# A change to a kernel

A Trainium2 kernel in raw Bass. Each change is traced through the code before it is run; then its result is given, and at the end why.

## The inputs

From the reference program:

~~~python
D_MODEL = 1024
BATCH = 1
SEQ = 512
DEPTH = 1
CHUNK = 64
GMLP_BLOCK = 128
GMLP_GROUPS = 8
GMLP_WIDTH = D_MODEL
GMLP_GROUP_WIDTH = GMLP_WIDTH // GMLP_GROUPS
HEAD_DIM = 64
N_HEADS = D_MODEL // HEAD_DIM
N_KV_HEADS = 4
WINDOW = 128
WINDOW_CHUNKS = WINDOW // CHUNK
ATTN_WIDTH = N_HEADS * HEAD_DIM
KV_WIDTH = N_KV_HEADS * HEAD_DIM
IN_SPLITS = (GMLP_WIDTH, GMLP_WIDTH, ATTN_WIDTH, KV_WIDTH, KV_WIDTH, D_MODEL, D_MODEL)
IN_WIDTH = sum(IN_SPLITS)
N_GROUPS = 4
EXPERTS_PER_GROUP = 8
N_EXPERTS = N_GROUPS * EXPERTS_PER_GROUP
TOP_K = 2
D_EXPERT = D_MODEL // 2
EPS = 1e-6
NEG_INF = -1e30
kernel_name = "hybrid_gmlp_swa_hmoe_block"
_drawn_inputs = setup_inputs
def setup_inputs(seed: int = 0) -> dict:
    key = jax.random.key(seed)
    ks = jax.random.split(key, 24)
    f32 = jnp.float32
    L = DEPTH
    def nrm(k, shape, scale):
        return jax.random.normal(k, shape, f32) * scale
    return {
        "x": nrm(ks[0], (BATCH, SEQ, D_MODEL), 1.0),
        "norm_mix_g": 1.0 + nrm(ks[1], (L, D_MODEL), 0.02),
        "w_in": nrm(ks[2], (L, D_MODEL, IN_WIDTH), D_MODEL ** -0.5),
        "gate_bias": nrm(ks[3], (L, 2 * D_MODEL), 0.1),
        "gmlp_ln_g": 1.0 + nrm(ks[4], (L, GMLP_WIDTH), 0.02),
        "gmlp_ln_b": nrm(ks[5], (L, GMLP_WIDTH), 0.02),
        "gmlp_w_s": nrm(ks[6], (L, GMLP_GROUPS, GMLP_BLOCK, GMLP_BLOCK), 0.5 * GMLP_BLOCK ** -0.5),
        "gmlp_b_s": 1.0 + nrm(ks[7], (L, GMLP_GROUPS, GMLP_BLOCK), 0.1),
        "attn_sinks": nrm(ks[8], (L, N_HEADS), 0.5),
        "w_branch_a": nrm(ks[9], (L, GMLP_WIDTH, D_MODEL), GMLP_WIDTH ** -0.5),
        "w_branch_b": nrm(ks[10], (L, ATTN_WIDTH, D_MODEL), ATTN_WIDTH ** -0.5),
        "w_out": nrm(ks[11], (L, D_MODEL, D_MODEL), D_MODEL ** -0.5),
        "norm_ffn_g": 1.0 + nrm(ks[12], (L, D_MODEL), 0.02),
        "w_router_group": nrm(ks[13], (L, D_MODEL, N_GROUPS), D_MODEL ** -0.5),
        "b_router_group": nrm(ks[14], (L, N_GROUPS), 0.01),
        "w_router_expert": nrm(ks[15], (L, D_MODEL, N_EXPERTS), D_MODEL ** -0.5),
        "b_router_expert": nrm(ks[16], (L, N_EXPERTS), 0.01),
        "w_gate": nrm(ks[17], (L, N_EXPERTS, D_MODEL, D_EXPERT), D_MODEL ** -0.5),
        "w_up": nrm(ks[18], (L, N_EXPERTS, D_MODEL, D_EXPERT), D_MODEL ** -0.5),
        "w_down": nrm(ks[19], (L, N_EXPERTS, D_EXPERT, D_MODEL), D_EXPERT ** -0.5),
        "norm_final_g": 1.0 + nrm(ks[20], (D_MODEL,), 0.02),
    }
def setup_inputs(seed=0):
    import zlib
    import numpy as np
    out = dict(_drawn_inputs(seed))
    spreads = {}
    factors = {'gmlp_ln_g': 3.913,
     'gmlp_ln_b': 4.912,
     'attn_sinks': 3.509,
     'b_router_group': 4.166,
     'b_router_expert': 3.314,
     'norm_final_g': 2.95}
    for name, (base, spread) in spreads.items():
        noise = np.random.default_rng([zlib.crc32(name.encode()), seed]).standard_normal(out[name].shape)
        drawn = base * np.exp(spread * noise) if base else spread * noise
        out[name] = __import__('jax').numpy.asarray(drawn.astype(out[name].dtype))
    for name, factor in factors.items():
        out[name] = (out[name] * factor).astype(out[name].dtype)
    return out
~~~

## The kernel

This version passes the check below. Parts that the changes do not touch are left out, as marked.

~~~python
from collections import namedtuple
from contextlib import ExitStack
import numpy as np
import concourse.bass as bass
from concourse import mybir
F32 = mybir.dt.float32
F32R = mybir.dt.float32r
BF16 = mybir.dt.bfloat16
F16 = mybir.dt.float16
I32 = mybir.dt.int32
ALU = mybir.AluOpType
ACT = mybir.ActivationFunctionType
AX = mybir.AxisListType
P = 128
# ... lines 15 to 19 left out
def build_block(nc, x, norm_mix_g, w_in, gate_bias, gmlp_ln_g, gmlp_ln_b, gmlp_w_s, gmlp_b_s,
# ... lines 21 to 31 left out
    REP = H // KVH
# ... lines 33 to 36 left out
    DE = w_gate.shape[3]
    FT = DE // P
# ... lines 39 to 54 left out
    LAST = ITERS - 1
# ... lines 56 to 63 left out
    assert GROUPS == KT == 8 and TT == 4 and KVH == 4 and REP == 4 and HD == ROWS == 64 and FT == 4
    base = -(-nc.sbuf_base // 64) * 64
    def at(name, shape, dt, kb):
        return nc.alloc_sbuf_tensor_at(name, shape, dt, offset=base + int(kb * KB))
# ... lines 68 to 101 left out
    ident = at("ident", [P, P], F32, 218)
# ... lines 103 to 105 left out
    gate_tail = at("gate_tail", [P, 2 * DE], F32, 214)
    gate_sixth = at("gate_sixth", [P, DE], F32, 196)
    gate_fifth = at("gate_fifth", [P, DE], F32, 209.5)
    ninth = at("ninth", [P, 8 * DE], F32, 112)
    gate_rest = at("gate_rest", [P, 2 * DE], F32, 200)
    first_down = [at(f"first_down{half}", [P, 4 * DE], F32, kb) for half, kb in enumerate((24, 136))]
    hn = at("hn", [P, TT, KT, P], F32, 96)
    hn_lo = at("hn_lo", [P, TT, KT, P], F32R, 96)
    hn_hi = at("hn_hi", [P, TT, KT, P], F32R, 112)
    h_high = at("h_high", [P, 2, 512], F32R, 112)
    h_low = at("h_low", [P, 2, 512], F32R, 116)
    ident_r = at("ident_r", [P, P], F32R, 120)
    hg = at("hg", [P, TT, KT, P], F32, 128)
    hgT = [at(f"hgT{j}", [P, KT, 2 * P], F32, 144 + 8 * j) for j in range(2)]
    packT = at("packT", [P, 2, KT, P], F32, 128)
    rows = at("rows", [P, KT * P], F32, 132)
    y_hi = at("y_hi", [P, D], F32R, 136)
    y_lo = at("y_lo", [P, D], F32R, 140)
    h_tok = at("h_tok", [P, TT, D], F32, 176)
    ffn_g = at("ffn_g", [P, D], F32, 192)
    w_router = at("w_router", [P, KT, NR], F32, 196)
    squares = at("squares", [P, 512], F32, 216)
    logits = at("logits", [P, TT, NR], F32, 198)
    b_router = at("b_router", [P, NR], F32, 198.5625)
    onehot = at("onehot", [P, TT, 2 * P], F32R, 192)
    onehotT = [at(f"onehotT{b}", [P, SEQ], F32R, kb) for b, kb in enumerate((196, 206))]
    silu_g = at("silu_g", [P, DE], F32, 200)
    actT = at("actT", [P, FT, P], F32, 200)
    act_rows = at("act_rows", [P, FT, P], F32, 202)
    sort_cmp = at("sort_cmp", [P, SORTED, SORTED], BF16, 194)
    order_cmp = at("order_cmp", [1, SORTED, SORTED], BF16, 194)
    weight_b = at("weight_b", [P, 2 * P], F32, 205)
    row_iota = at("row_iota", [P, 2 * P], F32, 213)
    weight_a = at("weight_a", [P, TT, 2 * P], F32, 214)
    final_g = at("final_g", [P, D], F32, 208)
    result = at("result", [P, TT, D], F32, 32)
    square_of = at("square_of", [P, 8, 512], F32, 0)
    taken = [0]
    def col(n):
        taken[0] += n
        assert taken[0] <= 220
        return small[:, taken[0] - n:taken[0]]
    mix_g, gate_b, ffn_gT, final_gT, sinks = col(KT), col(2 * KT), col(KT), col(KT), col(2 * REP)
    mean_sq, rstd, root_work = col(TT), col(TT), col(TT)
    ln_stats, ln_mv = col(TT * 12), col(TT * 2)
    neg_max, sink_e, denom = ([col(REP) for _ in range(2)] for _ in range(3))
    eps_col, x_root = col(1), col(TT)
    w_first, w_second, row_both = col(TT), col(TT), col(2 * TT)
    row_first, row_second = row_both[:, 0:TT], row_both[:, TT:2 * TT]
    row_weight = [col(1) for _ in range(2)]
    half_sq = ln_stats[:, 0:2 * TT]
    room = [208.0]
    def temp(name, shape, dt=F32):
        n = int(np.prod(shape[1:])) * (2 if dt == BF16 else 4) / KB
        room[0] += n
        assert room[0] <= 213
# ... lines 162 to 193 left out
    with ctx:
# ... lines 195 to 197 left out
        bank = low_banks + [by_side[:, side, :] for side in range(2)] + high_banks
        def sem(name):
            return ctx.enter_context(nc.semaphore(name))
        WIDE, TALL = 4, 8
# ... lines 202 to 284 left out
        Line = namedtuple("Line", "row_step onehot_ready pack_done pack_a pack_b gate_done up_done silu_ready rows_ready "
                          "rows_turned actT_ready y_left down_done y_hi_ready y_lo_ready weights_turned "
                          "row_weight_ready onehotT_ready spread_done h_added")
        main = Line(*(sem(name) for name in Line._fields))
# ... lines 289 to 296 left out
        tokens_summed, row_token_ready, rows_landed = (sem(n) for n in ("tokens_summed", "row_token_ready", "rows_landed"))
        rows_left, rows_right, left_turned, right_turned = (
            sem(n) for n in ("rows_left", "rows_right", "left_turned", "right_turned"))
        ordered, spare_loaded = sem("ordered"), sem("spare_loaded")
        gate_half_done, up_half_done, down_half_done = (sem(f"{name}_half_done") for name in ("gate", "up", "down"))
        last_loaded = [sem(f"last_loaded{c}") for c in range(4)]
        def wait_unit_used(eng, c):
            if c < Q:
                if c % 2 == 0:
                    eng.wait_ge(half_used, c // 2 + 1)
                else:
                    eng.wait_ge(act_tile_done, 4 * (c // 2 + 1))
            elif c < GA:
                eng.wait_ge(act_tile_done, 8 + 2 * (c - Q + 1))
            elif c < WO:
                if (c - GA) % 2 == 0:
                    eng.wait_ge(act_tile_done, 28 + (c - GA) + 2)
                else:
                    eng.wait_ge(dve_tile_done, (c - GA) + 1)
            elif c % 2 == 0:
                eng.wait_ge(half_used, 3 + (c - WO) // 2)
            else:
                eng.wait_ge(dve_tile_done, 16 + 4 * ((c - WO) // 2 + 1))
        PACK_BANKS = (2, 3, 7, 4)
        def packs_done(line, g):
# ... lines 322 to 327 stand in the diff
        def experts_of(i):
            return 4 if i in QUAD_ROUNDS else 2
        steps = [(i, m, a) for i in range(ITERS) for m in range(3) for a in range(experts_of(i) // 2)]
        step_at = {key: k for k, key in enumerate(steps)}
        STEPS_DONE = len(steps)
        LAST_STEPS = (STEPS_DONE - 2, STEPS_DONE - 1)
        FINAL_TOKENS = ((0, 1), (1, 2), (2, 4))
        LAST_PARTS = ((0, 2, 0, 2), (2, 4, 0, 1), (2, 3, 1, 2), (3, 4, 1, 2))
        assert STEPS_DONE % 4 == 0
        NINTH_FROM, NINTH_TO = 4, 9
        FIRST_LOADED = (96, 32, 32, 48)
        GATE_PARTS = ((0, 2), (2, 4), (4, 6))
        UP_PARTS = ((0, 2), (2, 4), (4, 8))
        Slot = namedtuple("Slot", "loaded count tiles")
        def slot_of(k):
            return k if k < NINTH_FROM else (k - 1) % 4
        def home(k, s):
            if (k, s) in ((NINTH_FROM, 1), (NINTH_TO, 0)):
                return ninth
            if NINTH_FROM < k < NINTH_TO:
                return R[(2 * k + s - 1) % 8]
            return R[0] if k == NINTH_FROM else R[1] if k == NINTH_TO else R[2 * slot_of(k) + s]
        LOADED = {k: slot_loaded[k] for k in range(4)}
        LOADED |= {4: up_ahead, 5: down_ahead, 6: slot_loaded[0], 7: slot_loaded[2], 8: slot_loaded[3], 9: up_ahead}
        LOADED |= {k: slot_loaded[slot_of(k)] for k in range(10, STEPS_DONE)}
        COUNT = dict(enumerate(FIRST_LOADED)) | {4: 48, 5: 16 * (1 + len(GATE_PARTS) + len(UP_PARTS)), 6: 16 * (len(UP_PARTS) + 3), 7: 64, 8: 64, 9: 64, 10: 64, 11: 64}
        def slots_of(i, m):
            ks = [step_at[i, m, a] for a in range(experts_of(i) // 2)]
            return [Slot(LOADED[k], sum(COUNT.get(q, 32) for q in range(k + 1) if LOADED[q] is LOADED[k]),
# ... lines 357 to 365 left out
        def _(sp):
# ... lines 367 to 413 left out
            sp.dma_start(hn_rows[0:1, :].rearrange("o (a n) -> (o a) n", n=HD), ident[HD:HD + D // HD, 0:HD]).then_inc(hn_stored, 16)
# ... lines 415 to 457 left out
            DONE = (main.gate_done, main.up_done, main.down_done)
# ... lines 459 to 482 left out
            sp.wait_ge(main.down_done, 1)
# ... lines 484 to 498 left out
            sp.wait_ge(main.down_done, 2)
# ... lines 500 to 510 left out
            for i in range(OVER_AT, ITERS):
# ... lines 512 to 515 left out
                for m, w in enumerate((w_gate, w_up, w_down)):
                    for a in range(n_e // 2):
# ... lines 518 to 525 left out
                        for part, (c0, c1, n0, n1) in enumerate(LAST_PARTS):
                            for s in range(4):
                                sp.dma_start(home(LAST_STEPS[s // 2], s % 2)[:, :]
                                             .rearrange("p (a c n) -> p a c n", a=1, c=FT)[:, :, c0:c1, n0 * 512:n1 * 512],
# ... lines 530 to 538 left out
        def _(pool):
            pool.memset(ident[:, :], 0.0).then_inc(ident_made, 1)
            pool.wait_ge(ident_made, 1)
            pool.affine_select(out=ident[:, :], in_=ident[:, :], compare_op=ALU.not_equal, fill=1.0, base=0,
# ... lines 543 to 588 left out
        def _(pe):
            def idle_products(n):
                for _ in range(n):
                    pe.matmul(bank[3][:, 0:P], ident[:, :], ident[:, :], start=True, stop=True)
            def turn_x(pair):
                for t in (2 * pair, 2 * pair + 1):
                    pe.wait_ge(x_normed, t + 1)
                    for k in range(WIDE):
                        at_col = k // 2 * 2 * P + t % 2 * P
                        mm = pe.transpose(bank[4 + 2 * pair + k % 2][:, at_col:at_col + P], xn_tok[:, t, k * P:(k + 1) * P], ident[:, :])
# ... lines 599 to 605 left out
            pe.transpose(bank[0][:, 0:5 * KT], vec_rows[:, :], ident[0:5 * KT, 0:5 * KT]).then_inc(vecs_psum, 1)
# ... lines 607 to 612 left out
            def wide_unit(c, kh, xT_hi, xT_lo, done, before_last=None):
# ... lines 614 to 616 left out
                for t in range(TT):
# ... lines 618 to 623 left out
                    for k in range(WIDE):
# ... lines 625 to 633 left out
                        first, last = (kh == 0 and k == 0), (kh == 1 and k == WIDE - 1)
                        pe.matmul(dst, xT_hi[:, kk, ts], w_h[:, k, :], start=first, stop=False)
                        pe.matmul(dst, xT_hi[:, kk, ts], w_l[:, k, :], start=False, stop=False)
                        mm = pe.matmul(dst, xT_lo[:, kk, ts], w_h[:, k, :], start=False, stop=last)
# ... lines 638 to 641 left out
            def first_unit():
# ... lines 643 to 645 left out
                def turn_upper(k):
                    for t in range(TT):
                        mm = pe.transpose(bank[4 + k][:, t * P:(t + 1) * P], xn_tok[:, t, (WIDE + k) * P:(WIDE + k + 1) * P],
                                          ident[:, :])
# ... lines 650 to 685 left out
            def attention_slot(s):
# ... lines 687 to 714 left out
                if 2 <= s < STEPS + 2:
# ... lines 716 to 720 left out
                    for r in range(REP):
                        mm = pe.transpose(bank[5 + s % 2][0:P if n else HD, r * P:(r + 1) * P], probs[s % 2][:, r, keys], ident[:, :])
                    mm.then_inc(turned, 1)
            for c in range(ZV, Q):
# ... lines 725 to 728 left out
                if c == 1:
                    pe.wait_ge(consts_loaded, 16 * 6)
                    for g in range(GROUPS):
                        mm = pe.transpose(bank[6 + g // 4][:, (g % 4) * P:(g % 4 + 1) * P], ws_nat[:, g, :], ident[:, :])
# ... lines 733 to 736 left out
            for c in range(ZU, GA):
                for m in range(2):
                    g = 2 * (c - ZU) + m
                    act_tile(c, m, 20 + g)
                    if g == 0:
                        pe.wait_ge(wsT_ready, 1)
                        pe.wait_ge(act_tile_read, 20)
                        for j in range(2):
                            for t in range(TT):
                                mm = pe.transpose(bank[6 + j][:, t * P:(t + 1) * P], vaT[:, j, t * P:(t + 1) * P], ident[:, :])
                        mm.then_inc(va_psum, 1)
                        for j in range(2):
                            for t in range(TT - 1):
                                mm = pe.transpose(bank[4 + j][:, t * P:(t + 1) * P],
                                                  vaT[:, j, t * P + HD:(t + 1) * P + HD], ident[:, :])
# ... lines 752 to 782 left out
            def turn_h(t):
# ... lines 784 to 787 left out
                for c in range(KT):
                    mm = pe.transpose(bank[4 + 2 * (t % 2) + c // 4][:, (c % 4) * P:(c % 4 + 1) * P],
                                      h_tok[:, t, c * P:(c + 1) * P], ident[:, :])
# ... lines 791 to 813 left out
            def keep_warm(n):
                for _ in range(n):
                    pe.matmul(bank[4][:, :], ident[:, :], h_tok[:, 0, 0:512], start=True, stop=True)
# ... lines 817 to 837 left out
            def turn_fetched(r, n, b):
                pe.wait_ge(rows_landed, 16 * r)
                for c in range(4 * n, 4 * n + 4):
                    mm = pe.transpose(bank[b][:, c % 4 * P:(c % 4 + 1) * P], rows[:, c * P:(c + 1) * P], ident[:, :])
# ... lines 842 to 849 left out
            def gather_rows(line, g):
                pe.wait_ge(line.onehot_ready, g)
                for c in range(KT):
                    for t in range(TT):
                        for part in (hn_hi, hn_lo):
                            mm = pe.matmul(bank[PACK_BANKS[c // 2]][:, (c % 2) * 2 * P:(c % 2 + 1) * 2 * P],
                                           part[:, t, c, :], onehot[:, t, :],
                                           start=(t == 0 and part is hn_hi), stop=(t == TT - 1 and part is hn_lo))
                    if c % 2 == 1:
                        mm.then_inc(line.pack_done, 1)
            def gather_half(n):
                for part in (hn_hi, hn_lo):
                    for t in range(TT):
                        mm = pe.matmul(bank[2 + n][:, :], onehot[:, t, P:2 * P],
                                       part[:, t, 4 * n:4 * n + 4, :].rearrange("p c q -> p (c q)"),
                                       start=(part is hn_hi and t == 0), stop=(part is hn_lo and t == TT - 1))
                mm.then_inc(main.pack_done, 1)
            def turn_gathered(n):
                pe.wait_ge((rows_left, rows_right)[n], 1)
                for c in range(4 * n, 4 * n + 4):
                    mm = pe.transpose(bank[2 + n][:, c % 4 * P:(c % 4 + 1) * P], rows[:, c * P:(c + 1) * P], ident[:, :])
                mm.then_inc((left_turned, right_turned)[n], 1)
            def project(line, slots, side, dst, done, packed=None, half_done=None, part_of=None, gathered=None, halves=(4,)):
                for slot in slots:
                    pe.wait_ge(slot.loaded, slot.count)
                n_e = 2 * len(slots)
                w = P // n_e
                for c in range(KT):
                    if gathered is not None and c % 4 == 0:
                        pe.wait_ge(line.pack_b if c else line.pack_a, gathered)
                    if packed is not None and c % 2 == 0:
                        pe.wait_ge(line.pack_b if c // 2 % 2 else line.pack_a, packed + c // 4)
                    for s in range(n_e):
                        mm = pe.matmul(dst[s * w:(s + 1) * w, :], packT[:, side, c, s * w:(s + 1) * w],
                                       part_of(s, c) if part_of else slots[s // 2].tiles[s % 2][:, c * DE:(c + 1) * DE],
                                       start=(c == 0), stop=(c == KT - 1))
                    if half_done is not None and c + 1 in halves:
                        mm.then_inc(half_done, 1)
                mm.then_inc(done, 1)
            def first_gate_part(s, c):
                if s == 0:
                    tile, c0 = (first_gate, 0) if c < 4 else (gate_fifth, 4) if c == 4 else (gate_sixth, 5) if c == 5 else (gate_tail, 6)
                else:
                    tile, c0 = (R[1], 0) if c < 6 else (gate_rest, 6)
                return tile[:, (c - c0) * DE:(c - c0 + 1) * DE]
            def turn_weights(line, odd):
                for t in range(TT):
# ... lines 897 to 908 stand in the diff
                w = P // n_e
                dones = line.y_left, line.down_done
                if half_done is not None:
                    if i == 0:
                        pe.wait_ge(spare_loaded, 16)
# ... lines 914 to 919 stand in the diff
                                if i == s == 0:
                                    w_s = first_down[c // 2][:, c % 2 * D:(c % 2 + 1) * D]
                                mm = pe.matmul(bank[5 + n][s * w:(s + 1) * w, :], actT[:, c, s * w:(s + 1) * w],
                                               w_s[:, n * 512:(n + 1) * 512],
                                               start=(c == 0), stop=(c == FT - 1))
                            if c == FT - 1:
                                mm.then_inc(dones[n], 1)
                        if c == FT // 2 - 1:
                            mm.then_inc(half_done, 1)
                    return
                for n, done in enumerate(dones):
                    if added is not None:
                        pe.wait_ge(line.h_added, added + n)
                    for c in range(FT):
                        for s in range(n_e):
                            mm = pe.matmul(bank[5 + n][s * w:(s + 1) * w, :], actT[:, c, s * w:(s + 1) * w],
                                           slots[s // 2].tiles[s % 2][:, c * D + n * 512:c * D + (n + 1) * 512],
                                           start=(c == 0), stop=(c == FT - 1))
                    mm.then_inc(done, 1)
            def project_last_down(slots, part):
                pe.wait_ge(last_loaded[part], 64)
                w = P // 4
                c0, c1, n0, n1 = LAST_PARTS[part]
                for c in range(c0, c1):
                    for n, done in ((0, main.y_left), (1, main.down_done))[n0:n1]:
                        for s in range(4):
                            mm = pe.matmul(bank[5 + n][s * w:(s + 1) * w, :], actT[:, c, s * w:(s + 1) * w],
                                           slots[s // 2].tiles[s % 2][:, c * D + n * 512:c * D + (n + 1) * 512],
                                           start=(c == 0), stop=(c == FT - 1))
                        if c == FT - 1:
                            mm.then_inc(done, 1)
# ... lines 951 to 961 left out
            def start_final(j):
                n, t, b = FINAL[j]
                pe.matmul(bank[b][:, :], ident[:, :], h_tok[:, t, n * 512:(n + 1) * 512], start=True, stop=False)
# ... lines 965 to 976 left out
            def fill(n, b=3):
                pe.matmul(bank[b][:, 0:n], ident[:, :], h_tok[:, 0, 0:n], start=True, stop=True)
            for _ in range(3):
                fill(256, 4)
            pe.wait_ge(hn_ready, TT)
            gather_first(0)
            number_rows(1, 1)
            gather_first(1)
            def run_round(i):
                odd = i % 2
                side = odd if i > 2 else 0
                if i >= 2 and i != OVER_AT:
                    pe.wait_ge(main.h_added, 8 * (i - 1))
                project(main, slots_of(i, 0), side, bank[0], main.gate_done, packed=None if odd or i < 4 else i + 1,
                        half_done=gate_half_done if i < 3 else None, part_of=None if i else first_gate_part,
                        gathered=i + 1 if i < 4 else None, halves=[c1 for _, c1 in GATE_PARTS] if i == 0 else (4,))
                if i == OVER_AT:
                    pe.wait_ge(main.h_added, 8 * i)
                if i:
                    turn_weights(main, odd)
                if i == 1:
                    number_rows(2, 2)
                project(main, slots_of(i, 1), side, bank[1], main.up_done, half_done=up_half_done if i < 2 else None,
                        halves=[c1 for _, c1 in UP_PARTS[:-1]] if i == 0 else (2, 4))
                if i == 0:
                    pe.wait_ge(first_weights, 1)
                    turn_weights(main, odd)
                if i == 1:
                    pe.wait_ge(row_token_ready, 2)
# ... lines 1006 to 1016 stand in the diff
                    pe.wait_ge(main.onehotT_ready, i + 1)
                    spread(main, i - 1, 1, 1 - odd)
                if i == 0:
                    pe.wait_ge(ranks_read, 1)
                project_down(main, slots_of(i, 2), i, 8 * (i - 1) + 3 if i else None, None if i > 1 else down_half_done)
                if i == 1:
                    pe.wait_ge(main.h_added, 8 * i)
                    for n in range(2):
                        turn_fetched(2, n, 2 + n)
                if i == 2:
                    pe.wait_ge(main.h_added, 8 * i)
                    pe.wait_ge(main.onehot_ready, 1)
                    pe.wait_ge(hn_lo_ready, TT)
                    for n in range(2):
                        gather_half(n)
                    for n in range(2):
                        turn_gathered(n)
                elif odd and i > 1:
                    pe.wait_ge(main.h_added, 8 * i)
                    gather_rows(main, i // 2 + 1)
            def finish():
                last, odd = LAST, LAST % 2
                pe.wait_ge(main.h_added, 8 * (last - 1))
                project(main, slots_of(last, 0), odd, bank[0], main.gate_done, packed=None if odd else last + 1)
                turn_weights(main, odd)
                for k in range(KT):
                    mm = pe.matmul(bank[1 if k < 4 else 4][:, (k % 4) * P:(k % 4 + 1) * P],
                                   final_gT[:, k:k + 1].to_broadcast([P, P]), ident[:, :], start=True, stop=True)
                mm.then_inc(final_g_psum, 1)
                spread(main, last - 1, 0, 1 - odd)
                pe.wait_ge(final_g_ready, 2)
                pe.wait_ge(main.silu_ready, last + 1)
                pe.wait_ge(main.onehotT_ready, last + 1)
                spread(main, last - 1, 1, 1 - odd)
                pe.wait_ge(main.h_added, 8 * last)
                for j in (0, 1, 2, 4):
                    start_final(j)
# ... lines 1054 to 1060 stand in the diff
                start_final(5)
                project_last_down(slots_of(last, 2), 1)
                project_last_down(slots_of(last, 2), 2)
                pe.wait_ge(main.y_hi_ready, 2 * last + 1)
                for j in range(4):
                    high_final(j)
                pe.wait_ge(main.y_lo_ready, 2 * last + 1)
                low_final(0)
                low_final(1)
                project_last_down(slots_of(last, 2), 3)
                low_final(2)
                low_final(3)
                start_split(6)
                pe.wait_ge(main.y_hi_ready, 2 * last + 2)
                for j in range(4, 7):
                    high_final(j)
                pe.wait_ge(main.y_lo_ready, 2 * last + 2)
                for j in range(4, 7):
                    low_final(j)
                start_split(7)
                high_final(7)
                low_final(7)
            def run_overflow():
                pe.wait_ge(main.h_added, 8 * OVER_AT)
                with pe.Fori(0, OV_PAIRS // 4) as j:
                    for q in range(4):
# ... lines 1087 to 1092 left out
                        turn_rows(over, o)
# ... lines 1094 to 1118 left out
        def _(act):
# ... lines 1120 to 1125 left out
            def split_hi(c):
# ... lines 1127 to 1129 left out
                act.activation(whi[c % 2][:, :], raw[c % 2][:, :], ACT.Copy).then_inc(hi_split, 1)
# ... lines 1131 to 1138 left out
            def attention_slot(s):
                if 2 <= s < STEPS + 2:
# ... lines 1141 to 1145 left out
                    act.activation(probsT[s % 2][keys, :, :], bank[5 + s % 2][keys, :].rearrange("k (r q) -> k r q", r=REP),
                                   ACT.Copy).then_inc(probsT_ready, 1)
# ... lines 1148 to 1164 left out
            def first_high(k):
                cols = slice(k * 512, (k + 1) * 512)
                act.wait_ge(first_loaded[k], 16)
                act.activation(whi[0][:, cols], raw[0][:, cols], ACT.Copy).then_inc(first_hi if k < WIDE - 1 else hi_split, 1)
            def high_x(pair, k):
# ... lines 1170 to 1172 left out
                act.activation(xnT_hi[:, k, pair * 2 * P:(pair + 1) * 2 * P],
                               bank[4 + 2 * pair + k % 2][:, k // 2 * 2 * P:(k // 2 + 1) * 2 * P], ACT.Copy,
# ... lines 1175 to 1191 left out
            for k in range(WIDE, KT):
                act.wait_ge(xnT_psum, k - 1)
                act.activation(xnT_hi[:, k, :], bank[k][:, :], ACT.Copy, scale=mix_g[:, k:k + 1]).then_inc(xhi_ready, 1)
# ... lines 1195 to 1202 left out
            for c in range(Q, ZU):
                start_unit(c)
                for m in range(2):
# ... lines 1206 to 1209 left out
                    if 8 <= j < 10:
                        act.activation(kT[:, j - 8, :], bank[j % 2][:, :], ACT.Copy).then_inc(act_tile_read, 1)
                    else:
                        dst = qT[:, j, :] if j < 8 else vaT[:, j - 10, :]
                        act.activation(dst, bank[j % 2][:, :], ACT.Copy).then_inc(act_tile_read, 1)
# ... lines 1215 to 1248 left out
            def copy_hgT(t, half):
                act.wait_ge(hgT_psum, t + 1)
                act.activation(hgT[t // 2][:, 4 * half:4 * half + 4, (t % 2) * P:(t % 2 + 1) * P],
                               bank[4 + 2 * (t % 2) + half][:, :].rearrange("p (c q) -> p c q", c=4),
                               ACT.Copy).then_inc(hgT_c if half else hgT_a, 1)
# ... lines 1254 to 1257 left out
            def scale_h(t):
                act.wait_ge(rstd_ready, t // 2 + 1)
                act.wait_ge(hg_ready, TT + t + 1)
                act.activation(hn[:, t, :, :], hg[:, t, :, :], ACT.Copy, scale=rstd[:, t:t + 1]).then_inc(hn_ready, 1)
            def high_h(t):
                act.activation(hn_hi[:, t, :, :], hn[:, t, :, :], ACT.Copy).then_inc(hn_hi_ready, 1)
# ... lines 1264 to 1271 left out
            copy_hgT(3, 1)
            scale_h(2)
            scale_h(3)
            act.wait_ge(route_sub, 1)
            act.activation(gexp[:, :, :], gexp[:, :, :], ACT.Exp).then_inc(route_exp, 1)
            act.wait_ge(route_sub, 2)
            act.activation(r4[5], r4[5], ACT.Exp).then_inc(route_exp, 1)
            def copy_pack(line, g):
                for c in (0, 4):
                    act.wait_ge(line.pack_done, packs_done(line, g) + c // 2 + 1)
                    act.activation(packT[:, :, c:c + 2, :].rearrange("p o c q -> p c o q"),
                                   bank[PACK_BANKS[c // 2]][:, :].rearrange("p (c o q) -> p c o q", c=2, o=2),
                                   ACT.Copy).then_inc(line.pack_a, 1)
            def copy_rows(n):
                act.wait_ge(main.pack_done, n + 1)
                act.activation(rows[:, n * 512:(n + 1) * 512], bank[2 + n][:, :], ACT.Copy).then_inc((rows_left, rows_right)[n], 1)
            def copy_turned(r, n, b):
                act.wait_ge((left_turned, right_turned)[n], r + 1)
                if 0 < r < 3:
                    act.wait_ge(main.up_done, r)
                act.activation(packT[:, r // 3, 4 * n:4 * n + 4, :], bank[b][:, :].rearrange("p (c q) -> p c q", c=4),
                               ACT.Copy).then_inc((main.pack_a, main.pack_b)[n], 1)
            def silu_rows(line, i):
                act.wait_ge(line.gate_done, i + 1)
                act.activation(silu_g[:, :], bank[0][:, :], ACT.Silu).then_inc(line.silu_ready, 1)
            def expert_pair(line, i, odd):
# ... lines 1298 to 1304 stand in the diff
                act.wait_ge((line.y_left, line.down_done)[n], i + 1)
                act.activation(y_hi[:, n * 512:(n + 1) * 512], bank[5 + n][:, :], ACT.Copy,
                               scale=row_weight[odd]).then_inc(line.y_hi_ready, 1)
            def turn_and_scale(line, i, odd):
                copy_actT(line, i)
                scale_rows(line, i, odd)
            def scale_rows(line, i, odd):
                act.wait_ge(line.row_weight_ready, i + 1)
                for n in range(2):
                    high_y(line, i, odd, n)
            copy_turned(0, 0, 2)
            for i in range(LAST):
                if i == OVER_AT:
                    n_over = act.value_load(ov_count[0:1, 0:1], min_val=0, max_val=OV_TILES)
                    with act.If(n_over > 0):
                        with act.Fori(0, OV_PAIRS // 2) as g:
                            copy_pack(over, g)
                            for odd in range(2):
                                expert_pair(over, 2 * g + odd, odd)
                        copy_pack(over, OV_PAIRS // 2)
                if i > 2:
                    expert_pair(main, i, i % 2)
                    if i % 2:
                        copy_pack(main, i // 2 + 1)
# ... lines 1329 to 1340 stand in the diff
                    high_h(2)
                    high_h(3)
                scale_rows(main, i, i % 2)
                if i == 2:
                    for n in range(2):
                        copy_rows(n)
                    for n in range(2):
                        copy_turned(3, n, 2 + n)
            act.wait_ge(main.gate_done, LAST + 1)
            act.activation(silu_g[:, :], bank[0][:, :], ACT.Silu).then_inc(main.silu_ready, 1)
            act.wait_ge(final_g_psum, 1)
            for n in range(2):
                act.activation(final_g[:, n * 512:(n + 1) * 512], bank[1 + 3 * n][:, :], ACT.Copy).then_inc(final_g_ready, 1)
            act.activation(x_root[:, 0:1], eps_col, ACT.Sqrt)
            act.wait_ge(main.h_added, 8 * LAST)
            act.activation(ident_r[:, :], ident[:, :], ACT.Copy)
            for j in range(2):
                act.activation(h_high[:, j, :], h_tok[:, 2 + j, 512:1024], ACT.Copy).then_inc(hn_hi_ready, 1)
            copy_actT(main, LAST)
            act.wait_ge(main.row_weight_ready, LAST + 1)
            high_y(main, LAST, LAST % 2, 0)
            def square_y(j):
                n, t, b = FINAL[j]
                act.wait_ge(last_spread, j + 1)
                act.activation(square_of[:, j, :], bank[b][:, :], ACT.Square, scale=float(D) ** -0.5,
# ... lines 1366 to 1370 left out
            def scale_y(j):
                n, t, b = FINAL[j]
                half = result[:, t, n * 512:(n + 1) * 512]
                act.activation(half, half, ACT.Copy, scale=rstd[:, t:t + 1]).then_inc(result_high, 1)
# ... lines 1375 to 1393 left out
        def _(dve):
# ... lines 1395 to 1416 left out
            def make_alibi():
# ... lines 1418 to 1422 left out
                for h in range(H):
                    pair, side, rr = h // (2 * REP), h // REP % 2, h % 2
                    half = slice(h % REP // 2 * HD, (h % REP // 2 + 1) * HD)
                    last = dve.tensor_scalar(alibi[half, pair * REP + 2 * side + rr, :], dist[half, :], -slopes[h], None, ALU.mult)
                last.then_inc(alibi_ready, 1)
                then(dve.tensor_scalar(gate_b, gate_b, 0.5, None, ALU.mult))
            def layernorm_stats():
                dve.wait_ge(consts_loaded, 16 * 6)
                for t in range(TT):
                    dve.wait_ge(act_tile_read, 4 + t + 1)
                    for n in range(2):
                        last = dve.bn_stats(ln_stats[:, t * 12 + n * 6:t * 12 + (n + 1) * 6],
                                            v_tok[:, t, n * 512:(n + 1) * 512])
                    then(last)
# ... lines 1437 to 1525 left out
            for c in range(ZV, Q):
# ... lines 1527 to 1530 left out
                if c == 1:
                    dve.wait_ge(wsT_psum, 1)
                    for g4 in range(2):
                        last = dve.tensor_copy(wsT[:, 4 * g4:4 * g4 + 4, :],
                                               bank[6 + g4][:, :].rearrange("p (g i) -> p g i", g=4))
                    then(last)
# ... lines 1537 to 1543 left out
            for c in range(ZU, GA):
                for m in range(2):
# ... lines 1546 to 1548 left out
                    if g == 0:
                        dve.wait_ge(va_psum, 1)
                        for j in range(2):
                            last = dve.tensor_copy(va_even[:, :, j * P:(j + 1) * P],
                                                   bank[6 + j][:, :].rearrange("p (t c) -> p t c", t=TT))
                        last.then_inc(va_ready, 1)
                        dve.wait_ge(va_psum, 2)
                        for j in range(2):
                            last = dve.tensor_copy(va_odd[:, :, j * P:(j + 1) * P],
                                                   bank[4 + j][:, 0:(TT - 1) * P].rearrange("p (t c) -> p t c", t=TT - 1))
                        last.then_inc(va_ready, 1)
# ... lines 1560 to 1783 left out
            def final_rows():
# ... lines 1785 to 1795 left out
                for first, jump in ROW_JUMPS:
                    if jump:
                        then(dve.tensor_scalar(delta[:, rest], place[:, rest], float(first), float(jump), ALU.is_ge, ALU.mult))
                        then(dve.tensor_tensor(base_row[:, rest], base_row[:, rest], delta[:, rest], ALU.add))
                then(dve.tensor_scalar(scan_b[:, :], expert_iota[:, :], SPACED, None, ALU.mult))
                then(dve.tensor_tensor(scan_a[:, :], scan_b[:, :], cap[:, :], ALU.add))
                then(dve.tensor_tensor(beyond[:, :, :], rank[:, :, :], wide_e(scan_a), ALU.is_ge))
                then(dve.tensor_tensor(rank[:, :, :], rank[:, :, :], wide_e(scan_b), ALU.subtract))
                then(dve.tensor_tensor(count[:, :], count[:, :], cap[:, :], ALU.subtract))
                then(dve.tensor_tensor(over_end[:, :, :], count[:, :].unsqueeze(2).to_broadcast([P, NE, MAX_OV]),
                                       first_row[:, 0:MAX_OV].unsqueeze(1).to_broadcast([P, NE, MAX_OV]), ALU.is_gt))
                then(dve.tensor_reduce(tiles_ov[:, :], over_end[:, :, :], AX.X, ALU.add))
                then(dve.tensor_copy(scan_a[:, :], tiles_ov[:, :]))
                src, dst, shift = scan_a, scan_b, 1
                while shift < NE:
                    dve.tensor_copy(dst[:, 0:shift], src[:, 0:shift])
                    then(dve.tensor_tensor(dst[:, shift:], src[:, shift:], src[:, 0:NE - shift], ALU.add))
                    src, dst, shift = dst, src, 2 * shift
                sums = src
                then(dve.tensor_tensor(delta[:, :], sums[:, :], tiles_ov[:, :], ALU.subtract))
                then(dve.tensor_scalar(delta[:, :], delta[:, :], float(ROWS), float(OV_ROW - 2 * P), ALU.mult, ALU.add))
                then(dve.tensor_tensor(delta[:, :], delta[:, :], base_row[:, :], ALU.subtract))
                then(dve.tensor_tensor(delta[:, :], delta[:, :], cap[:, :], ALU.subtract))
                then(dve.tensor_tensor(beyond[:, :, :], beyond[:, :, :], wide_e(delta), ALU.mult))
                then(dve.tensor_tensor(em[:, :, :], rank[:, :, :], wide_e(base_row), ALU.add))
                then(dve.tensor_tensor(em[:, :, :], em[:, :, :], beyond[:, :, :], ALU.add))
                pick_rows(em[:, :, :])
                mask_rows(2, row_short)
                then(dve.tensor_tensor(ov_cmp[:, :, :], sums[0:1, :].unsqueeze(1).to_broadcast([1, OV_TILES, NE]),
                                       ov_iota[:, 0:OV_TILES].unsqueeze(2).to_broadcast([1, OV_TILES, NE]), ALU.is_le))
                then(dve.tensor_reduce(ov_id[:, 0:OV_TILES], ov_cmp[:, :, :], AX.X, ALU.add))
                then(dve.tensor_scalar(ov_id[:, 0:OV_TILES], ov_id[:, 0:OV_TILES], float(NE - 1), None, ALU.min))
                then(dve.tensor_copy(ov_expert[:, :], ov_id[:, 0:OV_TILES]))
                dve.tensor_copy(ov_count[:, :], sums[0:1, NE - 1:NE]).then_inc(routed, 1)
            def row_weights(line, i, odd):
                dve.wait_ge(line.weights_turned, i + 1)
                dve.tensor_reduce(row_weight[odd], bank[7][:, :], AX.X, ALU.add).then_inc(line.row_weight_ready, 1)
                dve.tensor_scalar(onehotT[odd][:, :], bank[7][:, :], 0.0, None, ALU.is_gt).then_inc(line.onehotT_ready, 1)
# ... lines 1834 to 1842 stand in the diff
                    dve.wait_ge(line.y_hi_ready, 2 * i + n + 1)
                    dve.scalar_tensor_tensor(out=y_lo[:, n * 512:(n + 1) * 512], in0=bank[5 + n][:, :], scalar=row_weight[odd],
                                             in1=y_hi[:, n * 512:(n + 1) * 512].bitcast(F32), op0=ALU.mult,
                                             op1=ALU.subtract).then_inc(line.y_lo_ready, 1)
            def add_rows(line, i):
                for n in range(2):
                    for t in range(TT):
                        dve.wait_ge(line.spread_done, 8 * i + TT * n + t + 1)
                        part = h_tok[:, t, n * 512:(n + 1) * 512]
                        dve.tensor_tensor(part, bank[spread_banks(line, i)[n][t]][:, :], part, ALU.add).then_inc(line.h_added, 1)
            def copy_right(r, b):
                dve.wait_ge(right_turned, r + 1)
                if r:
                    dve.wait_ge(main.up_done, r)
                dve.tensor_copy(packT[:, 0, 4:8, :], bank[b][:, :].rearrange("p (c q) -> p c q", c=4)).then_inc(main.pack_b, 1)
            AHEAD = 2.0 * P * (GATHERS - OVER_AT // 2 - 1)
            read_ranks()
            sort_experts()
            copy_right(0, 3)
            for i in range(LAST):
                if i == 0:
                    first_group_weights()
                if i == OVER_AT:
                    n_over = dve.value_load(ov_count[0:1, 0:1], min_val=0, max_val=OV_TILES)
                    dve.wait_ge(main.h_added, 8 * (i - 1))
# ... lines 1868 to 1982 left out
~~~

## The check

Each version is built for the chip and then run in the instruction-level simulator with its race detector on. The run must end, and the outputs must be finite and agree with the reference within bounds. A version can fail by a data race, a semaphore race, a deadlock, NaN or inf, wrong values, a read of memory that it has not written, or a refusal by the build. The simulator fills memory that was never written with NaN and refuses most reads of bytes that still belong to an earlier tile.

## Change 1, to the kernel above

~~~diff
--- before.py
+++ after.py
@@ -322,6 +322,8 @@
             return 4 * g - 6 if line is main else 4 * g
         SPREAD_BANKS = ((2, 3, 5, 6), (7, 0, 1, 2))
         GATE_FIRST = ((0, 2, 3, 5), (6, 7, 1, 2))
+        def acted(line, i):
+            return i + 2 if line is main else i + 1
         def spread_banks(line, i):
             return GATE_FIRST if line is main and i == OVER_AT - 1 else SPREAD_BANKS
         FINAL = ((0, 0, 2), (0, 1, 3), (0, 2, 0), (0, 3, 1), (1, 0, 7), (1, 1, 4), (1, 2, 5), (1, 3, 6))
@@ -897,12 +899,18 @@
                     mm = pe.transpose(bank[7][:, t * P:(t + 1) * P], weight_a[:, t, odd * P:(odd + 1) * P], ident[:, :])
                 mm.then_inc(line.weights_turned, 1)
             def turn_rows(line, i):
-                pe.wait_ge(line.rows_ready, i + 1)
+                pe.wait_ge(line.rows_ready, acted(line, i))
                 for c in range(FT):
                     mm = pe.transpose(bank[4][:, c * P:(c + 1) * P], act_rows[:, c, :], ident[:, :])
                 mm.then_inc(line.rows_turned, 1)
+            def turn_first_rows():
+                for h in range(2):
+                    pe.wait_ge(main.rows_ready, h + 1)
+                    for c in range(2 * h, 2 * h + 2):
+                        mm = pe.transpose(bank[4 - 4 * h][:, c * P:(c + 1) * P], act_rows[:, c, :], ident[:, :])
+                    mm.then_inc(main.rows_turned, 1)
             def project_down(line, slots, i, added, half_done=None):
-                pe.wait_ge(line.actT_ready, i + 1)
+                pe.wait_ge(line.actT_ready, 1 if half_done is not None and i == 0 else acted(line, i))
                 for slot in slots:
                     pe.wait_ge(slot.loaded, slot.count)
                 n_e = 2 * len(slots)
@@ -914,6 +922,8 @@
                     else:
                         pe.wait_ge(line.h_added, added + 1)
                     for c in range(FT):
+                        if i == 0 and c == FT // 2:
+                            pe.wait_ge(main.actT_ready, 2)
                         for n in range(2):
                             for s in range(n_e):
                                 w_s = slots[s // 2].tiles[s % 2][:, c * D:(c + 1) * D]
@@ -1006,11 +1016,13 @@
                 if i not in (0, OVER_AT):
                     spread(main, i - 1, 0, 1 - odd)
                 elif i == 0:
+                    turn_first_rows()
                     for n in range(2):
                         turn_fetched(1, n, 2 + n)
                 else:
                     fill(512)
-                turn_rows(main, i)
+                if i:
+                    turn_rows(main, i)
                 if i == OVER_AT:
                     fill(256)
                 if i not in (0, OVER_AT):
@@ -1054,7 +1066,7 @@
                 project(main, slots_of(last, 1), odd, bank[1], main.up_done)
                 turn_rows(main, last)
                 start_final(3)
-                pe.wait_ge(main.actT_ready, last + 1)
+                pe.wait_ge(main.actT_ready, acted(main, last))
                 project_last_down(slots_of(last, 2), 0)
                 fill(512, 4)
                 fill(512, 4)
@@ -1298,7 +1310,7 @@
                 silu_rows(line, i)
                 turn_and_scale(line, i, odd)
             def copy_actT(line, i):
-                act.wait_ge(line.rows_turned, i + 1)
+                act.wait_ge(line.rows_turned, acted(line, i))
                 act.activation(actT[:, :, :], bank[4][:, :].rearrange("p (c q) -> p c q", c=FT),
                                ACT.Copy).then_inc(line.actT_ready, 1)
             def high_y(line, i, odd, n):
@@ -1329,12 +1341,17 @@
                     continue
                 silu_rows(main, i)
                 if i == 0:
+                    for h in range(2):
+                        act.wait_ge(main.rows_turned, h + 1)
+                        act.activation(actT[:, 2 * h:2 * h + 2, :], bank[4 - 4 * h][:, 2 * h * P:(2 * h + 2) * P]
+                                       .rearrange("p (c q) -> p c q", c=2), ACT.Copy).then_inc(main.actT_ready, 1)
                     copy_turned(1, 0, 2)
                 if i == 2:
                     act.wait_ge(main.up_done, 3)
                     high_h(0)
                     high_h(1)
-                copy_actT(main, i)
+                if i:
+                    copy_actT(main, i)
                 if i == 1:
                     copy_turned(2, 0, 2)
                 if i == 2:
@@ -1834,9 +1851,12 @@
             def act_on_rows(line, i):
                 dve.wait_ge(line.silu_ready, i + 1)
                 dve.wait_ge(line.up_done, i + 1)
-                dve.tensor_tensor(act_rows[:, :, :].rearrange("q c p -> q p c"),
-                                  silu_g[:, :].rearrange("q (p c) -> q p c", c=FT),
-                                  bank[1][:, :].rearrange("q (p c) -> q p c", c=FT), ALU.mult).then_inc(line.rows_ready, 1)
+                step = FT // 2 if line is main and i == 0 else FT
+                for c in range(0, FT, step):
+                    dve.tensor_tensor(act_rows[:, c:c + step, :].rearrange("q c p -> q p c"),
+                                      silu_g[:, :].rearrange("q (p c) -> q p c", c=FT)[:, :, c:c + step],
+                                      bank[1][:, :].rearrange("q (p c) -> q p c", c=FT)[:, :, c:c + step],
+                                      ALU.mult).then_inc(line.rows_ready, 1)
             def low_y(line, i, odd, halves=(0, 1)):
                 dve.wait_ge(line.row_weight_ready, i + 1)
                 for n in halves:
~~~

### Trace

1. The hunks in order.
 - `acted(line, i)` is new: i+2 for `main`, i+1 for `over`.
 - `turn_rows` waits `rows_ready` at `acted`. `turn_first_rows` is new: two halves, into `bank[4]` columns 0:256 and `bank[0]` columns 256:512, each with a `rows_turned` increment.
 - `project_down` waits `actT_ready` at 1 for round 0, else `acted`; within round 0 it waits for 2 at c == 2.
 - `run_round` calls `turn_first_rows` before `turn_fetched(1, …)` in round 0, and `turn_rows` otherwise.
 - `finish` waits `acted(main, last)`; `copy_actT` waits `rows_turned` at `acted`.
 - ACT in round 0 copies `actT` in two halves, each incrementing `actT_ready`.
 - DVE `act_on_rows` makes two products for main round 0, each incrementing `rows_ready`.

2. Are the semaphore counts consistent? On `main`, round 0 gives `rows_ready` 1 and 2 (step = 2, c = 0 and 2). Round 1 gives one more, 3 = acted(main, 1); round 2 gives 4; round `last` gives last+2. `rows_turned` is incremented twice by `turn_first_rows`, then once per `turn_rows`: 2, 3, …, last+2. `actT_ready` follows the same series. For `over`, step is FT, so each call adds one and `acted` stays i+1. In round 0 the PE waits for 1, then for 2 at c = 2; in round 1 `half_done` is set but i is 1, so it waits for 3. The printed counts agree; any further waiter on these semaphores in the left-out lines is unseen.

3. Can the new waits form a cycle? PE in round 0 does up projection, `turn_weights`, `turn_first_rows`, then `turn_fetched(1, n, 2 + n)`. ACT does `silu_rows`, the half copies, then `copy_turned(1, 0, 2)`, which needs `left_turned` 2 from `turn_fetched`. PE's second half waits `rows_ready` 2, from DVE, whose products wait only for `silu_ready` 1 and `up_done` 1. Neither half of `turn_first_rows` waits for ACT's copies. No cycle among the printed lines.

4. Is `bank[0]` free for the second half? It held the gate product, read by `silu_rows` for `silu_g`. PE's h = 1 transposes wait `rows_ready` 2, the DVE product behind it waited `silu_ready` 1, and that increment sits on the ACT read of `bank[0]`. So the overwrite follows the read. The next writer is round 1's gate `project`; before it, PE passed `pe.wait_ge(main.actT_ready, 2)`, which is on the ACT copy reading `bank[0]`. That line closes the bank question.

5. Does ACT reading `bank[4]` meet a PE write of that bank? The ACT copy of h = 0 runs after `rows_turned` 1, while PE may be transposing h = 1 into `bank[0]`, a different bank. DVE's second product reads `bank[1]`, a third. The Trainium skill's PSUM page says two engines collide on one bank and quadrant even at disjoint columns, so separate banks matter, and they are separate here. Transposes write whole fp32 columns with no accumulation across the halves, so the unwritten columns of each bank are never read: ACT reads 0:256 of `bank[4]` and 256:512 of `bank[0]`.

6. Are the new SBUF views right? The product for c = 0 writes `act_rows[:, 0:2, :]` from columns 4p+c of `silu_g` and `bank[1]`; c = 2 does the others. Shapes are [128, 128, 2] on all three operands. One input is in PSUM and one in SBUF, which VectorE allows. The transpose of h = 0 reads only `act_rows` c = 0, 1. This is sound in values, provided each source is still intact when read.

7. Is `silu_g` still intact for the second product? Its placement is `silu_g = at("silu_g", [P, DE], F32, 200)`. DE is 512, so it takes 2048 bytes, KB 200 to 202. Next line: `actT = at("actT", [P, FT, P], F32, 200)`, 4 × 128 × 4 = 2048 bytes, the same KB 200 to 202. The two names share every byte. Formerly one `rows_ready` increment covered the whole read of `silu_g`, so transposes, `rows_turned` and the `actT` write all came after it.

8. Follow the new chain by hand.
 - DVE product c = 0 completes: `rows_ready` = 1. DVE goes on to product c = 2, which reads `silu_g` columns 4p+2 and 4p+3 for all p, that is, across all of KB 200 to 202.
 - PE, h = 0: `rows_ready` 1 met, two transposes into `bank[4]`, `rows_turned` = 1.
 - ACT, h = 0: `act.wait_ge(main.rows_turned, h + 1)` met at 1. It writes `actT[:, 0:2, :]`, KB 200 to 201, which is `silu_g` columns 0 to 255.
 - DVE product c = 2 must read columns 2, 3, 6, 7, …, 254, 255 out of that range.

9. Does anything order the ACT write after the DVE read? Completion of product c = 2 is signalled through `rows_ready` 2. PE waits for that only at h = 1, after the `rows_turned` 1 increment was made. ACT itself waits on `gate_done` 1 (in `silu_rows`) and `rows_turned` 1; neither depends on product c = 2. DVE running its products in order makes the second start after the first, but says nothing to ACT about when the second ends. The write and the read are unordered. Which occurs first depends on whether two transposes plus semaphore hops outlast a 256-element product.

10. Remaining places. `act_rows` sits at KB 202 to 204, apart from `actT`; round 1's product waits `up_done` 2, after the PE transposes in PE order. `gate_rest` at KB 200 to 204 was read by the gate projection before `gate_done` 1. `project_down` at c = 0, 1 reads `actT` KB 200 to 201 while ACT writes 201 to 202: disjoint, and c = 2 is guarded. Round 1's `silu_g` write waits `gate_done` 2, which PE reaches after finishing round 0's reads of `actT`.

11. Weighing: counts, banks and shapes hold. The failing access is ACT's first half copy into `actT`, which lands in `silu_g` while DVE's second product may be reading it. A race detector that works from ordering should report it on any schedule; if the write really came early, wrong values would be the consequence, but the unordered pair is met first. The forecast is a data race.

Verdict before the run: it fails with a data race (chance of passing: 5 in 100).

### Result

The version failed with a data race.

~~~text
RaceCondition: Single-core race (core 0)
WRITE(actT_130) without proper synchronization with prior op READ(silu_g_129) which is DVE instruction #484, but this WRITE is only synchronized with DVE instructions through #483.
Prior Instruction I-8928 : DVE TensorTensor out=[dt.float32@act_rows_131_set+256:[[512, 128], [1, 128], [128, 2]]] in=[dt.float32@silu_g_129_set+2:[[512, 128], [4, 128], [1, 2]], dt.float32@bank1_set+2:[[512, 128], [4, 128], [1, 2]]] op=AluOpType.mult  update:S[rows_ready]++1
Current Instruction I-7690 : ACT Activation wait:S[rows_turned]>=1 out=[dt.float32@actT_130_set:[[512, 128], [1, 256]]] in=[dt.float32@by_side_set+512:[[1024, 128], [1, 256]], 0, 1, 0] func=ActivationFunctionType.Copy  update:S[actT_ready]++1
~~~

## Trying a fix

Steps 7 to 9 found it: the ACT write of `actT_130`, released by `rows_turned` >= 1, is ordered only through DVE #483, the first product; #484, the second, reads `silu_g_129`. ACT must wait for `rows_ready` 2 before its first copy; moving a tile needs space the printed lines do not prove free.

~~~diff
--- before.py
+++ after.py
@@ -1342,4 +1342,5 @@
                 silu_rows(main, i)
                 if i == 0:
+                    act.wait_ge(main.rows_ready, 2)
                     for h in range(2):
                         act.wait_ge(main.rows_turned, h + 1)
~~~

`rows_ready` reaches 2 only when the second product has finished, so both `actT` copies follow every read of `silu_g`. That product needs only `silu_ready` 1 and `up_done` 1, both raised earlier, so no cycle arises. Round 1's increment follows the two counted ones on DVE. The two-part products, transposes, copies and down projection remain. What is left is a left-out waiter on a shifted count, or a use of `bank[0]` not printed. Chance of passing: 88 in 100.

The patched version passed the check.

The run confirms the added wait in the simulator; no chip ran it. It cures the fault: with shared bytes this order is needed. It gives up overlapping ACT's first copy with DVE's second product; separate bytes for that half would keep it. The forecast's "both raised earlier" fits `silu_ready`, raised before ACT's wait; `up_done` 1 comes from PE and need only not depend on that wait. Waiters in left-out lines were a guess.

## Why change 1 failed

The deciding rule is that a write into bytes which two names share must be ordered after every read, under either name, that still needs the old contents, and a count raised by the first of two readers orders nothing after the second. It comes from the message and from the printed addresses. Before the change, `rows_ready` 1 stood for the whole read of `silu_g`, so the chain through the transposes to the `actT` write was enough. The Trainium skill's overview says engines run in parallel and unsynchronized access to the same memory is a real hazard, so a chip could compute with overwritten `silu_g` values (not run).

The trace in hindsight. Steps 7 to 9 decided it and hold. Recounted: 512 × 4 and 4 × 128 × 4 are both 2048 bytes; the first half of `actT` is columns 0 to 255; `rows_ready`, `rows_turned` and `actT_ready` stand at 2 after round 0, 3 after round 1 and last+2 at the end. Step 2 left unseen waiters open and step 3 spoke only for the printed lines; the patched version, which keeps these counts, settles both for the simulator. Step 10 named no second fault, and none showed.

To carry over. When one instruction is split so that its consumer can start on the first part, look up the address of everything the consumer chain writes; where the remaining part still reads those bytes, under the same or another name, the write must be ordered after that read.
